# A change to a kernel

A Trainium2 kernel in raw Bass. Each change is traced through the code before it is run; then its result is given, and at the end why.

## The inputs

From the reference program:

~~~python
D_MODEL = 1024
BATCH = 1
SEQ = 256
DEPTH = 2
HEAD_DIM = 64
N_HEAD_SLOTS = D_MODEL // HEAD_DIM
MIX_WIDTH = N_HEAD_SLOTS * HEAD_DIM
HEADS_PER_MIXER = N_HEAD_SLOTS // 2
KV_HEADS = 2
GROUP = HEADS_PER_MIXER // KV_HEADS
HQ = HEADS_PER_MIXER * HEAD_DIM
KVW = KV_HEADS * HEAD_DIM
Q_BLOCK = 128
NSA_CMP_LEN = 32
NSA_CMP_STRIDE = 16
NSA_SEL_LEN = 64
NSA_SEL_TOP = 8
NSA_WINDOW = 512
NSA_FORCE = 1e4
SWA_WINDOW = 128
MOBA_BLOCK = 256
MOBA_TOP = 3
MOBA_Q_CHUNK = 32
REL_BUCKETS = 32
REL_MAX_DIST = 128
D_FF = ((8 * D_MODEL // 3 + 255) // 256) * 256
RMS_EPS = 1e-6
NEG = -1e30
AB_WIDTH = HQ + 6 * KVW + 3 * HEADS_PER_MIXER + HQ + 2 * KVW
CD_WIDTH = HQ + 2 * KVW + 3 * HQ
N_EVEN = (DEPTH + 1) // 2
N_ODD = DEPTH // 2
DEPTH_2 = 1
MIX_WIDTH_2 = D_MODEL
ATTN_WIDTH = MIX_WIDTH_2 // 2
N_Q_HEADS = ATTN_WIDTH // HEAD_DIM
N_KV_HEADS = 2
KV_WIDTH = N_KV_HEADS * HEAD_DIM
TOK_WIDTH = MIX_WIDTH_2 - ATTN_WIDTH
N_TOK_HEADS = TOK_WIDTH // HEAD_DIM
CHUNK = 128
def setup_inputs(seed=0):
    out = dict(first_inputs(seed))
    for name, value in second_inputs(seed + 1).items():
        if name != "x":
            out[name + "_2"] = value
    return out
def setup_inputs(seed=0):
    import zlib
    import numpy as np
    out = dict(_drawn_inputs(seed))
    spreads = {}
    factors = {'swa_sinks': 8.0,
     'b_ada_2': 5.744,
     'g_norm1_2': 5.083,
     'g_q_2': 8.0,
     'g_k_2': 8.0,
     'g_tok_v_2': 8.0,
     'b_s_2': 8.0,
     'g_attn_out_2': 7.397,
     'g_tok_out_2': 7.247,
     'g_norm2_2': 5.274,
     'b_conv_2': 8.0}
    for name, (base, spread) in spreads.items():
        noise = np.random.default_rng([zlib.crc32(name.encode()), seed]).standard_normal(out[name].shape)
        drawn = base * np.exp(spread * noise) if base else spread * noise
        out[name] = __import__('jax').numpy.asarray(drawn.astype(out[name].dtype))
    for name, factor in factors.items():
        out[name] = (out[name] * factor).astype(out[name].dtype)
    return out
~~~

## The kernel

This version passes the check below. Parts that the changes do not touch are left out, as marked.

~~~python
import math
from contextlib import ExitStack
import numpy as np
import concourse.bass as bass
from concourse import mybir
F32 = mybir.dt.float32
F32R = mybir.dt.float32r
ALU = mybir.AluOpType
ACT = mybir.ActivationFunctionType
AX = mybir.AxisListType.X
P = 128
D = 1024
KT = D // P
S = 256
QT = S // P
HD = 64
H = 8
G = 2
FF = 2816
FT = FF // P
REL = 32
NCMP, CLEN, CSTR = 15, 32, 16
EPS = 1e-6
BIG = 1e30
UW = 1024
COPIES = 16
# ... lines 27 to 33 left out
for _name, _n in (("ab", AB_UNITS), ("f0", FFN_UNITS), ("cd", CD_UNITS), ("f1", FFN_UNITS),
                  ("sb", SB_UNITS), ("f2", FFN_UNITS)):
    BASE[_name] = _p
    _p += _n
# ... lines 38 to 60 stand in the diff
JOBS = [job for n, job in enumerate(MODS) if n not in ON_TENSOR]
JOBS_END = {"start": len(JOBS)}
for _name, _parts in (("ab", ((1, SCALE), (1, SHIFT), (0, GATE))),
# ... lines 64 to 70 left out
    JOBS_END[_name] = len(JOBS)
JOBS_DONE = {(m, j // KT): d + 1 for d, (m, j) in enumerate(JOBS)}
def rel_bucket(dist):
    n = np.maximum(dist, 0)
    nf = np.maximum(n, 1).astype(np.float32)
    large = 16 + (np.log(nf / np.float32(16)) / np.float32(math.log(8.0)) * np.float32(16)).astype(np.int32)
    return np.where(n < 16, n, np.minimum(large, 31))
def shape_constants():
    c = np.zeros((P, CONST_COLS), np.float32)
    def put(name, a):
        at, n = CONST[name]
        a = np.asarray(a, np.float32).reshape(a.shape[0], -1)
        assert a.shape[1] == n, name
        c[:a.shape[0], at:at + n] = a
# ... lines 85 to 103 left out
    put("sin", np.sin(ang))
    tri = np.where(i[:, None] < i[None, :], 0.0, -BIG)
    put("stickmask", np.concatenate([tri, np.zeros((P, P)), tri], 1))
    q = np.arange(S)
# ... lines 108 to 114 stand in the diff
        for m in range(NCMP):
# ... lines 116 to 131 stand in the diff
    def inc(self, ins):
        ins.then_inc(self.sem, 1)
# ... lines 134 to 143 left out
def build_program(nc, A):
    with ExitStack() as ctx:
        def sb(name, shape, dt=F32):
            return ctx.enter_context(nc.sbuf_tensor(name, shape, dt))
        def sem(name):
            return ctx.enter_context(nc.semaphore(name))
# ... lines 150 to 156 left out
        crow = sb("crow", [P, 2, D])
        proj = sb("proj", [P, 13, S])
# ... lines 159 to 167 stand in the diff
        sn = sb("sn", [P, 2, 512])
        pr = sb("pr", [P, 2, 512])
        pt = sb("pt", [P, 2, 512])
        sq = sb("sq", [P, 2, 512])
        lnms = sb("lnms", [P, S])
        rstd = sb("rstd", [P, S])
# ... lines 174 to 177 left out
        con = sb("con", [P, CONST_COLS])
        par = sb("par", [P, PARAM_COLS])
# ... lines 180 to 198 left out
        bank = [ctx.enter_context(nc.psum_tensor(f"bank{i}", [P, 512], F32)) for i in range(8)]
        def const(name, rows=P):
            at, n = CONST[name]
            return con[0:rows, at:at + n]
        def param(name, rows=P):
# ... lines 204 to 210 stand in the diff
        cvec = param("c")
# ... lines 212 to 224 stand in the diff
        unit_used = [sem(f"unit_used{i}") for i in range(3)]
# ... lines 226 to 228 left out
        mod_used = sem("mod_used")
        c_landed = sem("c_landed")
# ... lines 231 to 236 stand in the diff
        wst_landed = sem("wst_landed")
        misc_psum = sem("misc_psum")
        misc_taken = sem("misc_taken")
# ... lines 240 to 242 left out
        rstd_ready = sem("rstd_ready")
# ... lines 244 to 247 left out
        crow_psum = sem("crow_psum")
        crow_ready = sem("crow_ready")
# ... lines 250 to 253 left out
        h_ready = sem("h_ready")
# ... lines 255 to 330 left out
        out_ready = sem("out_ready")
# ... lines 332 to 338 stand in the diff
        SCALED0 = {"cd": 0, "sb": 18}
# ... lines 340 to 342 left out
        AB_NUMBER = {e: n for n, e in enumerate(AB_PROJ)}
# ... lines 344 to 350 stand in the diff
            t, tiles = (s // 2, ((5, 2, 0), (5, 3, 1))[s % 2]) if s < 8 else (s - 8, (9, 4, 2))
# ... lines 352 to 371 left out
        cs = lnms[:, :]
# ... lines 373 to 431 left out
        start_slots += [modbuf[:, 0, :], proj_flat[:, 0:D], proj_flat[:, D:2 * D], strips_flat[:, D:2 * D],
# ... lines 433 to 439 stand in the diff
                return 16 * ((d - JOBS_END["start"]) // 2 + 1)
            return 16 * ((d - JOBS_END["ab"]) // 4 + 1)
        def job_buffer(d):
            if d < JOBS_END["start"]:
# ... lines 444 to 472 left out
        def bcast(ap, shape):
            return ap.broadcast_to(shape)
# ... lines 475 to 482 left out
        def _(sp):
# ... lines 484 to 493 left out
            def load_job(d):
# ... lines 495 to 498 left out
                else:
                    sp.wait_ge(unit_used[d - JOBS_END["start"]], 1)
                dst, landed, _ = job_buffer(d)
                sp.dma_start(dst, A["mods"][d + len(ON_TENSOR)]).then_inc(landed, 16)
            def load_start_job(q):
                if 11 <= q < 15:
                    sp.wait_ge(mod_used, q - 8)
                sp.dma_start(start_slots[q], A["mods"][q]).then_inc(start_full[q], 16)
            def load_start_unit(e):
                sp.dma_start(start_units[e], A["weights"][e]).then_inc(unit_full[e], 16)
            class Cursor:
                job = JOBS_END["start"]
            def jobs_upto(n):
# ... lines 512 to 555 stand in the diff
                if s == 6:
                    sp.dma_start(con[:, CONST_FIRST:], A["consts"][:, CONST_FIRST:]).then_inc(con_landed, 16)
                for e in AB_FILL[s]:
# ... lines 559 to 584 left out
            for e in range(4, SB_UNITS):
                load_unit(BASE["sb"] + e + RING)
                jobs_upto(JOBS_END["f1"] + min(KT, 2 * e // 3))
                if e == 4:
                    sp.dma_start(wst, A["w_s"]).then_inc(wst_landed, 16)
            ffn("f2")
            for b in range(4):
                sp.wait_ge(out_ready, b + 1)
                sp.dma_start(A["out"][:, 2 * b:2 * b + 2, :], tt[:, 2 * b:2 * b + 2, :]).then_inc(out_stored, 16)
            sp.wait_ge(out_stored, 64)
        @block.gpsimd
        def _(pool):
# ... lines 597 to 608 stand in the diff
            chain = Count(act_done)
            def link(ins):
                chain.inc(ins)
                act.wait_ge(chain.sem, chain.now())
# ... lines 613 to 615 left out
            def split_high(p, i=None):
# ... lines 617 to 625 left out
                nc.scalar.activation(wH[:, slot, :], raw[:, slot, :], ACT.Copy).then_inc(hi_ready[c], 1)
            def split_upto(n):
                while hi.at < min(n, N_UNITS):
                    split_high(hi.at)
                    hi.at += 1
            def norm_rstd(n):
                act.wait_ge(sq_used, 4 * n + 4)
                link(nc.scalar.activation(lnms[:, :], bank[6][:, 0:S], ACT.Ln, bias=epst[:, 0:1], scale=1.0 / D))
                nc.scalar.activation(rstd[:, :], lnms[:, :], ACT.Exp, scale=-0.5).then_inc(rstd_ready, 1)
            def squares(n, ready, src):
                if n > 0:
# ... lines 637 to 647 stand in the diff
                squares(n, lambda b: act.wait_ge(x_landed[b // 2], 16) if a == 0 else act.wait_ge(x_ready, KT * (a - 1) + 2 * b + 2),
                        lambda b: xfl[:, b * 512:(b + 1) * 512])
                norm_rstd(n)
            def first_row(k):
                act.wait_ge(xr_ready, k // 2 + 1)
                act.wait_ge(mod_used, ON_VECTOR.index(2 * k) + 1)
                if 2 * k + 1 in ON_TENSOR:
                    act.wait_ge(shift_psum, ON_TENSOR.index(2 * k + 1) + 1)
                    link(nc.scalar.activation(mv[:, 0, k:k + 1], bank[6][:, S:S + 1], ACT.Identity,
                                              bias=modb[:, 0, k:k + 1]))
                else:
                    act.wait_ge(mod_used, ON_VECTOR.index(2 * k + 1) + 1)
# ... lines 660 to 716 left out
            def ffn(phase, norm, a):
# ... lines 718 to 773 left out
                if phase == "f0":
                    act.wait_ge(c_landed, 32)
                    nc.scalar.activation(crow[:, 1, :], crow[:, 1, :], ACT.Silu).then_inc(csil_ready, 1)
                nc.scalar.preload_act_table_set("natural_log_exp_and_others")
# ... lines 778 to 786 stand in the diff
                nc.scalar.activation(pt[:, n, :], bank[(2, 7)[n]][:, :],
                                     ACT.Copy).then_inc(misc_taken if n else table_half, 1)
            first_high(0)
# ... lines 790 to 798 stand in the diff
                src, dst = ab_neg_tile(b), ab_prob_tile(b)
# ... lines 800 to 806 left out
                if b >= 16:
                    h = ab_head(b)
                    nc.scalar.activation(sinkx[:, h, :], nm[:, b, :], ACT.Exp,
                                         bias=param("sinks")[:, h:h + 1]).then_inc(sink_exp, 1)
            def ab_weigh(s):
                act.wait_ge(weights_ready, s + 1)
                for b in (2 * s, 2 * s + 1):
                    p = ab_prob_tile(b)[:, 0:P]
                    nc.scalar.activation(p, p, ACT.Copy, scale=sm[:, b, 0:1]).then_inc(weighed_first, 1)
            def ab_take_pt(b):
# ... lines 817 to 819 left out
                nc.scalar.activation(pt[:, b % 2, 0:384], ab_turn_bank(b)[:, 0:384], ACT.Copy).then_inc(pt_ready, 1)
            def ab_features_high(f):
# ... lines 822 to 825 left out
                dst = aH[:, f, :] if f < 4 else hH[:, f - 4, 0:S]
                nc.scalar.activation(dst, ab_o_bank(f)[:, 0:S], ACT.Copy).then_inc(fT_high, 1)
# ... lines 828 to 834 stand in the diff
            nc.scalar.activation(gwH[:, :, :].rearrange("p k n -> p (k n)"), param("wga"),
                                 ACT.Copy).then_inc(gw_ready, 1)
            ab_take(2)
            for q in range(QT):
                if q == 0:
                    act.wait_ge(v_psum, 1)
                else:
# ... lines 842 to 853 stand in the diff
                    ab_take_pt(2 * s - 4)
# ... lines 855 to 858 left out
                if s == 5:
                    act.wait_ge(pcT_psum, 1)
                    nc.scalar.activation(pcT, bank[3][:, 0:S].rearrange("p (q n) -> p q n", q=QT),
                                         ACT.Copy).then_inc(pcT_ready, 1)
# ... lines 863 to 885 left out
            def stick_log(h):
                act.wait_ge(zabs_ready, h + 1)
                link(nc.scalar.activation(stick_sp[h % 2], stick_sp[h % 2], ACT.Exp, scale=-1.0))
                nc.scalar.activation(stick_sp[h % 2], stick_sp[h % 2], ACT.Ln,
                                     bias=ones[:, 0:1]).then_inc(zlog_ready, 1)
# ... lines 891 to 920 left out
                nc.scalar.activation(tt[:, n % 2, :], unit_tile("sb", e), ACT.Square,
                                     bias=ucol[:, e % 2:e % 2 + 1]).then_inc(qk_sq, 1)
                finish_unit("sb", e, unit_tile("sb", e))
# ... lines 924 to 959 left out
                finish_unit("sb", e, unit_tile("sb", e), ACT.Gelu_apprx_tanh)
# ... lines 961 to 968 left out
            finish_unit("sb", 10, unit_tile("sb", 10))
# ... lines 970 to 1025 left out
        def _(dve):
            chain = Count(dve_done)
            def link(ins):
                chain.inc(ins)
                dve.wait_ge(chain.sem, chain.now())
# ... lines 1031 to 1041 left out
            def split_upto(n):
                while lo.at < min(n, N_UNITS):
                    split_low(lo.at)
                    lo.at += 1
# ... lines 1046 to 1066 left out
            def take(name):
                dve.wait_ge(misc_psum, misc[name] + 1)
            def taken(ins):
                ins.then_inc(misc_taken, 1)
# ... lines 1071 to 1087 left out
            def add_pair(n, b):
                buf = squares_buffer(n, b)
                dve.wait_ge(sq_ready, 4 * n + b + 1)
                V.tensor_tensor(buf[:, 0:S], buf[:, 0:S], buf[:, S:2 * S], ALU.add).then_inc(pair_ready, 1)
# ... lines 1092 to 1123 left out
            def take_unit(phase, e, scale=1.0):
# ... lines 1125 to 1131 left out
                if scale == 1.0:
                    ins = V.tensor_tensor(dst, src, rstd[:, :], ALU.mult)
                else:
                    ins = V.scalar_tensor_tensor(out=dst, in0=src, scalar=scale, in1=rstd[:, :], op0=ALU.mult, op1=ALU.mult)
# ... lines 1136 to 1164 left out
            def take_o(j, a0, col, signal=None):
                dve.wait_ge(pv_done, a0 + H)
                for q in range(QT):
                    dst = otok[:, q, col:col + 512].rearrange("p (h d) -> p h d", d=HD)
                    src = bank[2 * (j % 2) + q][:, :].rearrange("p (h d) -> p h d", d=HD)
                    ins = V.tensor_tensor(dst, src, bcast(rg[:, :, q:q + 1], [P, H, HD]), ALU.mult)
# ... lines 1171 to 1179 left out
            def ffn(phase, m):
# ... lines 1181 to 1185 left out
                def step(t):
# ... lines 1187 to 1201 left out
                    else:
# ... lines 1203 to 1210 left out
                        for n in range(2):
                            z = sq[:, t % 2, n * S:(n + 1) * S]
                            dst = pr[:, t % 2, n * S:(n + 1) * S]
# ... lines 1214 to 1217 left out
                        for n in range(2):
                            z = sq[:, t % 2, n * S:(n + 1) * S]
                            dst = pr[:, t % 2, n * S:(n + 1) * S]
                            ins = V.scalar_tensor_tensor(out=dst[:, 0:S - 1], in0=z[:, 1:S],
# ... lines 1222 to 1241 left out
                    step(t)
# ... lines 1243 to 1248 stand in the diff
            V.scalar_tensor_tensor(out=sc1[:, 0:4, :], in0=modb[:, 0:4, KT:2 * KT], scalar=1.0, in1=nw[:, :, 0],
                                   op0=ALU.add, op1=ALU.mult)
# ... lines 1251 to 1255 left out
            def first_norm(b):
                V.tensor_tensor(tt[:, 2 * b:2 * b + 2, :], x[:, 2 * b:2 * b + 2, :],
                                bcast(rstd[:, :].unsqueeze(1), [P, 2, S]), ALU.mult).then_inc(xr_ready, 1)
            def first_low(k):
# ... lines 1260 to 1267 stand in the diff
            jobs_upto(2)
# ... lines 1269 to 1275 left out
            jobs_upto(JOBS_END["start"])
            for k in range(2, 6):
                first_low(k)
# ... lines 1279 to 1290 stand in the diff
            split_upto(8)
            take("gates")
            taken(V.tensor_copy(gates_f, bank[7][0:24, 0:S]))
            split_upto(9)
            def compressed_input(e, n):
                dve.wait_ge(proj_done, e + 1)
                base_ap = proj[:, e, :]
                win = bass.AP(base_ap.tensor, base_ap.offset, [list(base_ap.ap[0]), [1, CLEN], [CSTR, NCMP]])
                V.tensor_tensor(pt[:, n, :].rearrange("p (l n) -> p l n", n=16)[:, :, 0:NCMP], win,
                                bcast(param("pe").unsqueeze(2), [P, CLEN, NCMP]), ALU.add).then_inc(kpe_ready, 1)
            def ab_neg(b):
                h, dst = ab_head(b), ab_neg_tile(b)
# ... lines 1303 to 1306 left out
                bk = ab_score_bank(b)
# ... lines 1308 to 1311 left out
            def ab_weigh(s):
                t, sums = ab_heads(s)[0], sm[:, 2 * s:2 * s + 2, :]
                if s < 8:
                    dve.wait_ge(prob_ready, 2 * s + 2)
                    link(V.reciprocal(sums, sums))
                    gates = gt[:, :, :].rearrange("p q (g t j) -> p t j g q", g=G, j=3)[:, t, 1 + s % 2]
                    ins = V.tensor_tensor(sums, sums, gates, ALU.mult)
# ... lines 1319 to 1331 left out
                V.tensor_tensor(low, ab_o_bank(f)[:, 0:S], high.bitcast(F32), ALU.subtract).then_inc(fT_ready, 1)
# ... lines 1333 to 1344 stand in the diff
                    ab_weigh(s - 1)
# ... lines 1346 to 1348 left out
                        ab_features_low(f)
# ... lines 1350 to 1355 stand in the diff
                    link(V.tensor_copy(kc[0:HD, 0, 0:NCMP], bank[7][0:HD, 0:NCMP]))
                    taken(V.tensor_copy(kc[HD:P, 1, 0:NCMP], bank[6][HD:P, 0:NCMP]))
# ... lines 1358 to 1362 left out
                if s == 2:
                    take("vrep")
                    rep = bank[7][:, 0:P].rearrange("p (g d) -> p g d", g=G)
                    for t in range(4):
                        hm = bcast(const("headmask").rearrange("p (g t) -> p t g", g=G)[:, t].unsqueeze(2), [P, G, HD])
                        ins = V.tensor_tensor(vcb(t).rearrange("p (g d) -> p g d", g=G), rep, hm, ALU.mult)
# ... lines 1369 to 1378 stand in the diff
                    s3 = cs.rearrange("p (r n) -> p r n", n=16)
                    link(V.tensor_reduce(cm[:, 0, :], s3, AX, ALU.min))
                    V.tensor_tensor(s3, s3, bcast(cm[:, 0, :].unsqueeze(2), [P, 16, 16]),
# ... lines 1382 to 1412 left out
            for e in range(18):
# ... lines 1414 to 1420 stand in the diff
                take_unit("cd", e, CD_SCALE[e])
                split_upto(base + e + 6)
# ... lines 1423 to 1522 left out
            link(V.tensor_scalar(qgain[:, 0:1], param("gqk")[:, 0:1], 0.125, None, ALU.mult))
# ... lines 1524 to 1529 left out
                        link(V.tensor_scalar(out, src, param("gqk")[:, 1:2], None, ALU.mult))
# ... lines 1531 to 1577 left out
            for q in range(QT):
                ins = V.tensor_tensor(otok[:, q, 0:512].rearrange("p (h d) -> p h d", d=HD),
# ... lines 1580 to 1612 left out
        def _(pe):
# ... lines 1614 to 1621 left out
            def misc_free(name):
                if misc[name] > 0:
                    pe.wait_ge(misc_taken, misc[name])
            def sum_square(n, b):
                if b == 0 and n >= 1:
                    pe.wait_ge(rstd_ready, n)
# ... lines 1628 to 1634 stand in the diff
                mm(bank[6][:, 0:S], ones, buf[:, 0:S], start=(b == 0), stop=False, skip_group_check=True)
                mm(bank[6][:, 0:S], ones, buf[:, S:2 * S], start=False, stop=(b == 3),
# ... lines 1637 to 1652 left out
            def first_pair(p0, outs, a, width):
# ... lines 1654 to 1657 left out
                for k in range(KT):
                    pe.wait_ge(h_ready, KT * a + k + 1)
                    for e in range(2):
                        cols = slice(k * P, (k + 1) * P)
# ... lines 1662 to 1739 left out
            def keep_clock(bk, n):
                for _ in range(n):
                    mm(bk[:, 384:512], ident, ones, start=True, stop=True, skip_group_check=True)
# ... lines 1743 to 1788 left out
            def scores(a, h, qtile, ktile):
                r = slice((h // 4) * HD, (h // 4 + 1) * HD)
                q, k = proj[r, qtile + h % 4, :], proj[r, ktile, :]
                bk = bank[4 + slot_of(a)]
# ... lines 1793 to 1802 left out
            def first_columns(e, k):
                if k == 0:
                    pe.wait_ge(unit_full[e], 16)
                pe.wait_ge(row_ready, k + 1)
                last = mm(proj_bank("ab", e)[:, 0:S], start_units[e][:, k * P:(k + 1) * P], tt[:, k, :],
                          start=(k == 0), stop=(k == KT - 1), skip_group_check=True)
                if k == KT - 1:
                    last.then_inc(unit_used[e], 1)
            def first_values(k):
                if k == 0:
                    for e in range(3, 6):
                        pe.wait_ge(unit_full[e], 16)
                cols = slice(k * P, (k + 1) * P)
                for q in range(QT):
                    out = bank[q][:, 0:384].rearrange("p (c n) -> p c n", c=3)
                    row = tt[:, k, q * P:(q + 1) * P]
                    if q == 0 or k < KT - 1:
                        last = mm(out, row, start_values[:, :, cols], start=(k == 0), stop=(k == KT - 1),
                                  skip_group_check=True)
                        if k == KT - 1:
                            last.then_inc(v_psum, 1)
                    else:
                        for c in range(3):
# ... lines 1826 to 1866 stand in the diff
                for l in range(CLEN):
                    for g in range(G):
# ... lines 1869 to 1877 left out
                last.then_inc(misc_psum, 1)
# ... lines 1879 to 1892 left out
            def ab_scores(s):
                t, qt, kt, _ = ab_heads(s)
# ... lines 1895 to 1917 left out
            def ab_pv(s):
                t, _, _, vcol = ab_heads(s)
# ... lines 1920 to 1927 left out
                cols = [slice(i * HD, (i + 1) * HD) for i in range(2)]
# ... lines 1929 to 1940 left out
            def ab_out(e):
# ... lines 1942 to 1949 left out
                for m in range(KT):
                    last = three(bank[2 + m // 2][:, (m % 2) * S:(m % 2 + 1) * S], wH[:, slot, m * P:(m + 1) * P],
                                 wL[:, slot, m * P:(m + 1) * P], high, low, kt == 0 and m % 2 == 0, kt == 7)
# ... lines 1953 to 1978 stand in the diff
                if s == 3:
                    misc_free("cscore")
# ... lines 1981 to 1987 left out
                    last.then_inc(misc_psum, 1)
# ... lines 1989 to 2025 left out
            def stick_z(h):
                r = slice((h % 2) * HD, (h % 2 + 1) * HD)
                q, k = proj[r, 5 + h // 2, :], proj[r, 9 + h // 2, :]
                bk = bank[5]
                if h >= 1:
                    pe.wait_ge(zabs_ready, h)
# ... lines 2032 to 2038 stand in the diff
                    pe.wait_ge(proj_done, PROJ0["cd"] + 15)
# ... lines 2040 to 2062 left out
            def stick_suffix(h):
# ... lines 2064 to 2066 left out
                bk, w = bank[7], stick_sp[h % 2]
# ... lines 2068 to 2226 left out
def kernel(**inputs):
# ... lines 2228 to 2250 left out
    wga = w[:, cuts["ga"]:cuts["ga"] + 24]
# ... lines 2252 to 2278 left out
    params = np.zeros((P, PARAM_COLS), np.float32)
    def put(name, v, rows=P, at=0):
        c0 = PARAM[name][0] + at
        params[:rows, c0:c0 + v.shape[1]] = v
# ... lines 2283 to 2290 left out
    put("gout", tiles(a["g_attn_out_2"][0]))
    put("gout", tiles(a["g_tok_out_2"][0]), at=4)
    put("gqk", np.tile(a["g_q_2"][0], 2)[:, None])
    put("gqk", np.tile(a["g_k_2"][0], 2)[:, None], at=1)
    put("gtokv", np.tile(a["g_tok_v_2"], (P, 1)))
    put("sinks", np.tile(a["swa_sinks"], (P, 1)))
    put("pe", np.tile(a["nsa_cmp_pe"][0].T, (2, 1)))
    put("wga", wga.reshape(KT, P, 24).transpose(1, 0, 2).reshape(P, -1))
    cw = np.concatenate([a["w_conv_2"][0], a["b_conv_2"]], 0)
    cw = cw.reshape(4, 2, FT, P).transpose(3, 2, 1, 0)
# ... lines 2301 to 2326 stand in the diff
                                                a["nsa_cmp_wv"][0].transpose(1, 0, 2)])),
# ... lines 2328 to 2330 left out
    aps = {n: nc.dram_tensor(f"in_{n}", v.shape, F32, kind="ExternalInput").ap() for n, v in arrays.items()}
    aps["table"] = nc.dram_tensor("bias_table", (P, 1024), F32, kind="Internal").ap()
    aps["out"] = nc.dram_tensor("out_dram", (P, KT, S), F32, kind="ExternalOutput").ap()
# ... lines 2334 to 2337 left out
~~~

## The check

Each version is built for the chip and then run in the instruction-level simulator with its race detector on. The run must end, and the outputs must be finite and agree with the reference within bounds. A version can fail by a data race, a semaphore race, a deadlock, NaN or inf, wrong values, a read of memory that it has not written, or a refusal by the build. The simulator fills memory that was never written with NaN and refuses most reads of bytes that still belong to an earlier tile. The race detector takes semaphore waits and drains, with what follows from them, as order. Queue order serves between TensorE's matmuls and transposes, except in the row-tile case below; on another engine it does not order a compute instruction's write after an earlier compute instruction's read, whatever the distance. It also counts as data races, when nothing orders them, two engines on one PSUM bank and 32-partition quadrant, reads included; two matmuls from different row tiles of one tiling mode into one bank and quadrant; and two Pool instructions in which different Q7 cores both read or both write the same 16 partitions, the cores being counted from each operand's start partition. A wait on an engine's compute instruction covers its earlier compute instructions. Most reads of SBUF or PSUM bytes last written under another tensor's name are refused, padding included.

## Change 1, to the kernel above

~~~diff
--- before.py
+++ after.py
@@ -38,23 +38,22 @@
 N_UNITS = _p
 CONST = {}
 _c = 0
-for _name, _n in (("ident", P), ("ones", P), ("cmpmask", QT * 16), ("rowvalid", QT), ("select", P), ("headmask", H),
+for _name, _n in (("ident", P), ("ones", P), ("rowvalid", QT), ("select", P), ("headmask", H),
                   ("blockones", P), ("rot", P), ("tri", P), ("neg1", P), ("cos", S), ("sin", S),
                   ("stickmask", 3 * P)):
     CONST[_name] = (_c, _n)
     _c += _n
 CONST_COLS = _c
-CONST_START = CONST["cmpmask"][0]
 CONST_FIRST = CONST["blockones"][0]
 PARAM = {}
 _c = 0
 for _name, _n in (("c", KT), ("modb", 6 * 24), ("normw", 11 * KT), ("sinks", H),
-                  ("relblock", 32), ("wga", KT * 24), ("pe", CLEN), ("gout", 8), ("gqk", 2),
+                  ("wga", KT * 24), ("pe", CLEN), ("gout", 8), ("gqk", 2),
                   ("gtokv", HD), ("conv", FT * 8), ("bs", 4 * P)):
     PARAM[_name] = (_c, _n)
     _c += _n
 PARAM_COLS = _c
-PARAM_FIRST = PARAM["relblock"][0]
+PARAM_FIRST = PARAM["wga"][0]
 SHIFT, SCALE, GATE = range(3)
 MODS = [(0, part * KT + k) for k in range(KT) for part in (SCALE, SHIFT)]
 ON_TENSOR = [2 * KT - 1]
@@ -108,7 +107,6 @@
     n = np.arange(16)
     dist = q[:, None] - (CSTR * n + CLEN - 1)[None]
     ok = (dist >= 0) & (n < NCMP)[None]
-    put("cmpmask", np.where(ok, 0.0, BIG).reshape(QT, P, 16).transpose(1, 0, 2))
     put("rowvalid", ok.any(1).astype(np.float32).reshape(QT, P).T)
     sel = np.zeros((NCMP, P), np.float32)
     for h in range(H):
@@ -116,16 +114,12 @@
             sel[m, h * 16 + m] = 1.0
     put("select", sel)
     put("headmask", (i[:, None] // 16 == np.arange(H)[None]).astype(np.float32))
-    hot = np.zeros((4, REL, 4, S), np.float32)
-    for m in range(NCMP):
-        hot[m % 4, rel_bucket(dist[:, m]), m // 4, q] = 1.0
-    hot_cmp = hot.reshape(P, 4 * S)
     far = 255 - np.arange(512)
-    rel = np.zeros((REL + 2, 768), np.float32)
+    rel = np.zeros((REL + 2, 512), np.float32)
     rel[rel_bucket(far), np.arange(512)] = -1.0
-    rel[REL, 0:512] = far < 0
-    rel[REL + 1, 0:512] = far >= 128
-    return c, hot_cmp, rel
+    rel[REL] = far < 0
+    rel[REL + 1] = far >= 128
+    return c, rel
 class Count:
     def __init__(self, sem):
         self.sem, self.n, self.i, self.per = sem, 0, None, 0
@@ -159,9 +153,8 @@
         cw_values = [t.rearrange("p (l e) -> p l e", e=HD)
                      for t in (proj[:, 9:13, :].rearrange("p a s -> p (a s)"), modbuf[:, 3, :])]
         vt = sb("vt", [P, QT, 5, P])
-        strips = sb("strips", [P, 8, S, 2])
-        wst = strips[:, 0:2, :, :].rearrange("p a s j -> p (a s j)").rearrange("p (h c) -> p h c", h=H)
-        bc = sb("bc", [P, QT, 16, H])
+        strips = sb("strips", [P, 4, S, 4])
+        wst = strips[:, 0, :, :].rearrange("p s j -> p (s j)").rearrange("p (h c) -> p h c", h=H)
         otok = sb("otok", [P, QT, D])
         tt = otok[:, :, :].rearrange("p q (k s) -> p (q k) s", s=S)
         cw = otok[:, :, :].rearrange("p q n -> p (q n)").rearrange("p (l e) -> p l e", e=HD)
@@ -204,7 +197,7 @@
             at, n = PARAM[name]
             return par[0:rows, at:at + n]
         def strip(n, cols=slice(0, S)):
-            return strips[:, n // 2, cols, n % 2]
+            return strips[:, n // 4, cols, n % 4]
         ident, ones = const("ident"), const("ones")
         normw = param("normw").rearrange("p (n k) -> p n k", k=KT)
         modb = param("modb").rearrange("p (m j) -> p m j", j=24)
@@ -212,13 +205,12 @@
         conv = param("conv").rearrange("p (t c) -> p t c", c=8)
         xfl = x[:, :, :].rearrange("p k s -> p (k s)")
         ttf = tt.rearrange("p k s -> p (k s)")
-        rel = strips[0:REL + 2, 0:2, :, :].rearrange("p a s j -> p (a s j)")[:, 0:768]
-        hot_cmp = proj[:, 9:13, :].rearrange("p a s -> p (a s)")
+        rel = strips[0:2 * (REL + 2), 0, :, :].rearrange("p s j -> p (s j)")[:, 0:S + 4 * P]
         par_landed = sem("par_landed")
         con_landed = sem("con_landed")
         x_landed = [sem(f"x_landed{i}") for i in range(2)]
         rel_landed = sem("rel_landed")
-        hot_landed = sem("hot_landed")
+        cs_ready = sem("cs_ready")
         raw_full = [sem(f"raw_full{i}") for i in range(RING)]
         hi_ready = [sem(f"hi_ready{i}") for i in range(3)]
         lo_ready = [sem(f"lo_ready{i}") for i in range(3)]
@@ -231,6 +223,7 @@
         shift_psum = sem("shift_psum")
         kc_zero = sem("kc_zero")
         cw_landed = sem("cw_landed")
+        cwv_landed = sem("cwv_landed")
         table_half = sem("table_half")
         table_out = sem("table_out")
         strips_landed = sem("strips_landed")
@@ -332,7 +325,7 @@
         out_stored = sem("out_stored")
         PAIRED = [0, 1, 3, 5, 7, 10]
         NORMS = ["A0", "B0", "A1", "B1", "A2", "B2", "A3", "B3", "A4", "A5", "A6"]
-        MISC = ["table", "bc", "gates", "gatesT", "cmpk", "cmpv", "vrep", "cscore"]
+        MISC = ["table", "gates", "gatesT", "cmpk", "cmpv", "vrep", "cscore"]
         misc = {name: i for i, name in enumerate(MISC)}
         PROJ0 = {"ab": 0, "cd": 13, "sb": 31}
         NPROJ = {"ab": 13, "cd": 18, "sb": 14}
@@ -344,7 +337,7 @@
         AB_STEPS = 15
         AB_FILL = [[8], [9], [10], [], [11], [12], [13], [14], [15], [16], [17], [18], [19, 20], [21, 22], [23]]
         def ab_split(s):
-            return min(29, max(e for fill in AB_FILL[:s + 1] for e in fill) + 5)
+            return min(29, 10 + 2 * s, max(e for fill in AB_FILL[:s + 1] for e in fill) + 5)
         def ab_jobs(s):
             return min(JOBS_END["ab"], JOBS_END["start"] + (24 * (s + 1) + 13) // 14)
         def ab_heads(s):
@@ -433,7 +426,7 @@
                         strips_flat[:, 2 * D:3 * D], raw[:, 2, :], raw[:, 3, :], raw[:, 4, :], raw[:, 5, :],
                         strips_flat[:, 3 * D:4 * D]]
         raw_freed = [1, 2, 12, 13, 14, 15]
-        warm = rstd[:, 0:P]
+        warm = con[:, CONST_FIRST:CONST_FIRST + P]
         ON_VECTOR = [n for n in range(2 * KT) if n not in ON_TENSOR]
         def job_value(d):
             if d < JOBS_END["ab"]:
@@ -512,44 +505,40 @@
                 while Cursor.job < n:
                     load_job(Cursor.job)
                     Cursor.job += 1
-            sp.dma_start(par[:, 0:PARAM_FIRST], A["params"][:, 0:PARAM_FIRST]).then_inc(par_landed, 16)
             sp.dma_start(crow[0:1, 1, :], A["c"][0:1, :]).then_inc(c_landed, 16)
-            sp.dma_start(con[:, 0:CONST_START], A["consts"][:, 0:CONST_START]).then_inc(con_landed, 16)
-            sp.dma_start(rel, A["rel"]).then_inc(rel_landed, 16)
             for half in range(2):
                 ks = slice(half * KT // 2, (half + 1) * KT // 2)
                 sp.dma_start(x[:, ks, :], A["xT"][:, ks, :]).then_inc(x_landed[half], 16)
+            sp.dma_start(par[:, 0:PARAM_FIRST], A["params"][:, 0:PARAM_FIRST]).then_inc(par_landed, 16)
+            sp.dma_start(rel, A["rel"]).then_inc(rel_landed, 16)
             load_start_job(0)
+            load_start_job(1)
             load_start_unit(0)
-            load_start_job(1)
             load_start_unit(1)
+            load_start_job(2)
+            load_start_job(3)
             load_start_job(15)
-            load_start_job(2)
-            load_start_unit(2)
-            load_start_job(3)
-            for e in range(3, 6):
+            for e in range(2, 6):
                 load_start_unit(e)
             for q in range(4, 15):
                 load_start_job(q)
             load_unit(6)
-            sp.dma_start(hot_cmp, A["hot_cmp"]).then_inc(hot_landed, 16)
             sp.dma_start(par[:, PARAM_FIRST:], A["params"][:, PARAM_FIRST:]).then_inc(par_landed, 16)
-            sp.dma_start(con[:, CONST_START:CONST_FIRST], A["consts"][:, CONST_START:CONST_FIRST]).then_inc(con_landed, 16)
+            sp.dma_start(con[:, 0:CONST_FIRST], A["consts"][:, 0:CONST_FIRST]).then_inc(con_landed, 16)
             load_unit(7)
             load_unit(8)
             load_unit(9)
+            sp.wait_ge(h_ready, KT)
             sp.wait_ge(unit_used[2], 2)
-            sp.wait_ge(h_ready, KT)
             for g in range(G):
                 sp.dma_start(cw[g * HD:(g + 1) * HD], A["cmp_w"][0]).then_inc(cw_landed, 16)
             for p in range(10, 12):
                 load_unit(p)
             jobs_upto(JOBS_END["start"] + 2)
-            sp.wait_ge(misc_psum, misc["bc"] + 1)
             for n in range(2):
                 for g in range(G):
                     sp.dma_start(cw_values[n][g * HD:(g + 1) * HD],
-                                 A["cmp_w"][1][:, n * CLEN // 2:(n + 1) * CLEN // 2]).then_inc(cw_landed, 16)
+                                 A["cmp_w"][1][:, n * CLEN // 2:(n + 1) * CLEN // 2]).then_inc(cwv_landed, 16)
             for p in range(12, 14):
                 load_unit(p)
             for s in range(AB_STEPS):
@@ -597,12 +586,14 @@
             nc.gpsimd.memset(warm, 1.0).then_inc(warm_ready, 1)
             nc.gpsimd.memset(kc[:, :, :], 0.0).then_inc(kc_zero, 1)
             nc.gpsimd.memset(epst[:, :], EPS).then_inc(eps_ready, 1)
+            pool.wait_ge(rstd_ready, 1)
+            nc.gpsimd.memset(cs, BIG).then_inc(cs_ready, 1)
             pool.wait_ge(table_out, 16)
-            pool.wait_ge(mod_used, JOBS_END["start"])
+            pool.wait_ge(mod_used, 11)
             pool.wait_ge(shift_psum, 1)
             for a in (0, 4, 1, 5, 2, 6, 3, 7):
-                diag = bass.AP(A["table"].tensor, 2 * (P - 1 - a),
-                               [[8 * 1024 - 2 * 8, COPIES], [1024, 8], [1, 2 * S]])
+                diag = bass.AP(A["table"].tensor, 4 * (P - 1 - a),
+                               [[8 * 1024 - 4 * 8, COPIES], [2048, 4], [1, 4 * S]])
                 pool.dma_start(strips[a:P:8].rearrange("p a s j -> p a (s j)"), diag).then_inc(strips_landed, 16)
         @block.scalar
         def _(act):
@@ -637,11 +628,6 @@
                     act.wait_ge(sq_used, 4 * n)
                 for b in range(4):
                     ready(b)
-                    if n == 0 and b % 2 == 1:
-                        half = b // 2
-                        act.wait_ge(crow_psum, half + 1)
-                        nc.scalar.activation(crow[:, 0, half * 512:(half + 1) * 512], bank[(3, 5)[half]][:, :],
-                                             ACT.Copy).then_inc(crow_ready, 1)
                     nc.scalar.activation(squares_buffer(n, b), src(b), ACT.Square).then_inc(sq_ready, 1)
             def norm_a(a):
                 n = NORMS.index(f"A{a}")
@@ -778,9 +764,9 @@
                 if norm is not None:
                     norm_b(norm, phase)
             nc.scalar.preload_act_table_set("natural_log_exp_and_others")
-            act.wait_ge(par_landed, 16)
             act.wait_ge(eps_ready, 1)
             norm_a(0)
+            act.wait_ge(par_landed, 16)
             first_row(0)
             act.wait_ge(misc_psum, misc["table"] + 1)
             for n in range(2):
@@ -790,9 +776,10 @@
             for k in range(1, 7):
                 first_row(k)
                 first_high(k)
-            act.wait_ge(table_half, 1)
-            act.wait_ge(misc_taken, misc["table"] + 1)
-            act.dma_start(A["table"], pt[:, :, :].rearrange("p a b -> p (a b)")).then_inc(table_out, 16)
+                if k == 4:
+                    act.wait_ge(table_half, 1)
+                    act.wait_ge(misc_taken, misc["table"] + 1)
+                    act.dma_start(A["table"], pt[:, :, :].rearrange("p a b -> p (a b)")).then_inc(table_out, 16)
             first_row(7)
             first_high(7)
             def ab_exp(b):
@@ -828,7 +815,7 @@
             def ab_take(e):
                 n = AB_NUMBER[e]
                 take_proj("ab", e, proj[:, AB_TILE[n], :], -0.125 if AB_TILE[n] >= 5 else 1.0)
-            split_upto(7)
+            split_upto(8)
             for e in range(2):
                 ab_take(e)
             act.wait_ge(par_landed, 32)
@@ -842,12 +829,10 @@
                     wait_unit(act, 5)
                 nc.scalar.activation(vt[:, q, 0:3, :], bank[q][:, 0:384].rearrange("p (c n) -> p c n", c=3),
                                      ACT.Copy).then_inc(vab_ready, 1)
-            split_upto(10)
             ab_take(6)
-            split_upto(11)
+            split_upto(9)
             act.wait_ge(misc_psum, misc["gatesT"] + 1)
             nc.scalar.activation(small[:, 0:48], bank[7][:, 0:48], ACT.Exp, scale=-1.0).then_inc(misc_taken, 1)
-            split_upto(12)
             ab_take(7)
             for s in range(AB_STEPS):
                 if 2 <= s <= 9:
@@ -1243,6 +1228,10 @@
                 lo.at = base + 3 * FT + 4
                 if phase != "f2":
                     split_upto(base + 3 * FT + 5)
+            for half in range(2):
+                dve.wait_ge(crow_psum, half + 1)
+                V.tensor_copy(crow[:, 0, half * 512:(half + 1) * 512], bank[(3, 5)[half]][:, :]).then_inc(crow_ready, 1)
+                add_pair(0, half)
             dve.wait_ge(par_landed, 16)
             link(V.tensor_scalar(nsink[:, :], param("sinks"), -1.0, None, ALU.mult))
             nw = normw[:, 0:8, :].rearrange("p (m n) k -> p m n k", n=2)
@@ -1260,8 +1249,8 @@
                 dve.wait_ge(hH_ready, k + 1)
                 V.tensor_tensor(hL[:, k, 0:S], tt[:, k, :], hH[:, k, 0:S].bitcast(F32),
                                 ALU.subtract).then_inc(h_ready, 1)
-            for b in range(4):
-                add_pair(0, b)
+            add_pair(0, 2)
+            add_pair(0, 3)
             jobs_upto(1)
             dve.wait_ge(rstd_ready, 1)
             first_norm(0)
@@ -1279,12 +1268,6 @@
             split_upto(7)
             first_low(6)
             first_low(7)
-            take("bc")
-            dve.wait_ge(con_landed, 32)
-            link(V.tensor_scalar(bc[:, :, :, :].rearrange("p q n h -> p (q n h)"), bank[2][:, 0:S], -1.0, None,
-                                 ALU.mult))
-            cmask = bcast(const("cmpmask").rearrange("p (q n) -> p q n", q=QT).unsqueeze(3), [P, QT, 16, H])
-            taken(V.tensor_tensor(bc[:, :, :, :], bc[:, :, :, :], cmask, ALU.add))
             dve.wait_ge(gw_ready, 1)
             V.tensor_tensor(gwL[:, :, :].rearrange("p k n -> p (k n)"), param("wga"),
                             gwH[:, :, :].rearrange("p k n -> p (k n)").bitcast(F32), ALU.subtract).then_inc(gw_ready, 1)
@@ -1333,12 +1316,10 @@
             dve.wait_ge(table_out, 16)
             dve.wait_ge(par_landed, 32)
             compressed_input(0, 0)
-            compressed_input(1, 1)
-            split_upto(11)
             dve.wait_ge(misc_taken, misc["gatesT"] + 1)
             link(V.tensor_scalar(small[:, 0:48], small[:, 0:48], 1.0, None, ALU.add))
             link(V.reciprocal(gt[:, :, :].rearrange("p q n -> p (q n)"), small[:, 0:48]))
-            split_upto(12)
+            dve.wait_ge(con_landed, 16)
             dve.wait_ge(strips_landed, 16 * (P // COPIES))
             for s in range(AB_STEPS):
                 if 1 <= s <= 12:
@@ -1350,6 +1331,8 @@
                 if s < 12:
                     ab_neg(2 * s)
                     ab_neg(2 * s + 1)
+                if s == 0:
+                    compressed_input(1, 1)
                 if s == 1:
                     take("cmpk")
                     dve.wait_ge(kc_zero, 1)
@@ -1369,10 +1352,13 @@
                     taken(ins)
                 if s == 3:
                     take("cscore")
+                    dve.wait_ge(cs_ready, 1)
                     for q in range(QT):
-                        dst = cs[:, q * P:(q + 1) * P].rearrange("p (g t n) -> p g t n", g=G, n=16)
-                        src = bank[7][:, q * P:(q + 1) * P].rearrange("p (t g n) -> p g t n", g=G, n=16)
-                        bias = bc[:, q].rearrange("p n (g t) -> p g t n", g=G)
+                        n = (7, NCMP)[q]
+                        dst = cs[:, q * P:(q + 1) * P].rearrange("p (g t n) -> p g t n", g=G, n=16)[:, :, :, 0:n]
+                        src = bank[7][:, q * P:(q + 1) * P].rearrange("p (t g n) -> p g t n", g=G, n=16)[:, :, :, 0:n]
+                        at = (1 - q) * P + CLEN - 1
+                        bias = strips[:, 0:G, at:S:CSTR, :].rearrange("p g n t -> p g t n")
                         ins = V.tensor_tensor(dst, src, bias, ALU.add)
                         taken(ins) if q == QT - 1 else link(ins)
                     dve.wait_ge(misc_taken, misc["cscore"] + 1)
@@ -1414,7 +1400,7 @@
                 if e == 16:
                     neg_scores(24, MOBA_ORDER[0])
                 if e == 17:
-                    dve.wait_ge(con_landed, 48)
+                    dve.wait_ge(con_landed, 32)
                     stick_in(0)
                     values(VALUES["cd"][16])
                     break
@@ -1628,7 +1614,7 @@
                 buf = squares_buffer(n, b)
                 if n in PAIRED:
                     pe.wait_ge(pair_ready, 4 * PAIRED.index(n) + b + 1)
-                    mm(bank[6][:, 0:S], ones, buf[:, 0:S], start=(b == 0), stop=(b == 3),
+                    mm(bank[6][:, 0:S], warm if n == 0 else ones, buf[:, 0:S], start=(b == 0), stop=(b == 3),
                        skip_group_check=True).then_inc(sq_used, 1)
                     return
                 pe.wait_ge(sq_ready, 4 * n + b + 1)
@@ -1826,41 +1812,46 @@
                             mm(out[:, c], row, start_values[:, c, cols], start=False, stop=True,
                                skip_group_check=True).then_inc(unit_used[c], 1)
             pe.wait_ge(warm_ready, 1)
-            for _ in range(5):
-                mm(bank[0][:, 384:512], warm, warm, start=True, stop=True, skip_group_check=True)
-            pe.wait_ge(con_landed, 16)
+            def keep_warm(bk, n):
+                for _ in range(n):
+                    mm(bk[:, 384:512], warm, warm, start=True, stop=True, skip_group_check=True)
+            keep_warm(bank[0], 5)
             pe.wait_ge(c_landed, 16)
             for half in range(2):
-                mm(bank[(3, 5)[half]][:, :], const("ones", 1), crow[0:1, 1, half * 512:(half + 1) * 512], start=True, stop=True,
+                mm(bank[(3, 5)[half]][:, :], warm[0:1, :], crow[0:1, 1, half * 512:(half + 1) * 512], start=True, stop=True,
                    skip_group_check=True).then_inc(crow_psum, 1)
             norm_sums("A0")
             pe.wait_ge(rel_landed, 16)
             for half in range(2):
-                out = bank[(2, 7)[half]][:, :].rearrange("p (n j) -> p n j", j=2)
-                for j in range(2):
-                    last = mm(out[:, :, j], rel[:, 512 + j * P:512 + (j + 1) * P], rel[:, half * S:(half + 1) * S], start=True, stop=True,
+                out = bank[(2, 7)[half]][:, :].rearrange("p (n j) -> p n j", j=4)
+                for j in range(4):
+                    last = mm(out[:, :, j], rel[:, S + j * P:S + (j + 1) * P], rel[:, half * P:(half + 1) * P], start=True, stop=True,
                               skip_group_check=True)
             last.then_inc(misc_psum, 1)
-            keep_clock(bank[0], 2)
+            keep_warm(bank[0], 4)
             pe.wait_ge(par_landed, 16)
             for e in range(2):
                 first_columns(e, 0)
+            keep_warm(bank[0], 4)
             pe.wait_ge(rstd_ready, 1)
             shift_product(15)
-            first_columns(2, 0)
-            keep_clock(bank[0], 3)
-            for e in range(3):
+            for e in range(2):
                 first_columns(e, 1)
-            first_values(0)
-            first_values(1)
-            misc_free("bc")
-            keep_clock(bank[2], 6)
+            for k in range(2):
+                first_columns(2, k)
+            for k in range(2):
+                first_values(k)
+            misc_free("gates")
+            keep_warm(bank[2], 3)
             for k in range(2, KT):
                 for e in range(3):
                     first_columns(e, k)
                 first_values(k)
             def compress(name, n):
-                pe.wait_ge(cw_landed, 32 if n == 0 else 96)
+                if n == 0:
+                    pe.wait_ge(cw_landed, 32)
+                else:
+                    pe.wait_ge(cwv_landed, 64)
                 pe.wait_ge(kpe_ready, n + 1)
                 misc_free(name)
                 win = pt[:, n, :].rearrange("p (l n) -> p l n", n=16)
@@ -1953,26 +1944,19 @@
                     if kt == 7 and m in (1, 3, 5):
                         last.then_inc(y_ready, 1)
                 last.then_inc(unit_used[e % 3], 1)
-            pe.wait_ge(hot_landed, 16)
-            pe.wait_ge(par_landed, 32)
-            hot = hot_cmp.rearrange("p (g q) -> p g q", g=4)
-            for q in range(QT):
-                for g in range(4):
-                    last = mm(bank[2][:, q * P + g * 32:q * P + (g + 1) * 32], hot[:, g, q * P:(q + 1) * P],
-                              param("relblock"), start=True, stop=True, skip_group_check=True)
-            last.then_inc(misc_psum, 1)
             ab_project(6)
+            misc_free("gates")
             pe.wait_ge(gw_ready, 2)
             for k in range(KT):
                 last = three(bank[7][0:24, 0:S], gwH[:, k], gwL[:, k], hH[:, k, 0:S], hL[:, k, 0:S], k == 0, k == KT - 1)
             last.then_inc(misc_psum, 1)
             ab_project(7)
             misc_free("gatesT")
+            pe.wait_ge(con_landed, 16)
             for q in range(QT):
                 last = nc.tensor.transpose(bank[7][:, q * 24:(q + 1) * 24], gates_f[:, q * P:(q + 1) * P],
                                            const("ident", 24)[:, 0:24])
             last.then_inc(misc_psum, 1)
-            pe.wait_ge(con_landed, 32)
             for s in range(AB_STEPS):
                 if s < 12:
                     ab_scores(s)
@@ -2032,7 +2016,7 @@
                 mm(bk[:, 0:S], k[:, 0:P], q, start=True, stop=True, skip_group_check=True)
                 mm(bk[:, S:3 * P], k[:, P:S], q[:, P:S], start=True, stop=True,
                    skip_group_check=True).then_inc(z_psum, 1)
-            pe.wait_ge(con_landed, 48)
+            pe.wait_ge(con_landed, 32)
             base = BASE["cd"]
             for e in range(18):
                 if e == 16:
@@ -2301,26 +2285,25 @@
     put("conv", cw.reshape(P, -1))
     bs = a["b_s_2"][0].reshape(4, 2, P)
     put("bs", np.repeat(bs.transpose(1, 0, 2), HD, 0).reshape(P, -1))
-    blk = np.zeros((4, REL, 4, H), np.float32)
-    for n in range(4):
-        blk[n, :, n, :] = a["rel_table"][:, :H]
-    put("relblock", blk.reshape(P, 32))
     matrices = [*a["mod_w"].reshape(4, D, MW), a["w_ada_2"][0][:, 0:MW], a["w_ada_2"][0][:, MW:]]
     mods = np.zeros((len(MODS), P, D), np.float32)
     for n, (m, j) in enumerate(MODS):
         cols = matrices[m][:, j * P:(j + 1) * P]
         mods[n] = cols.reshape(KT, P, P).transpose(1, 0, 2).reshape(P, D) if n in ON_TENSOR else cols.T
-    consts, hot_cmp, rel = shape_constants()
+    consts, far = shape_constants()
     heads_of = np.concatenate([a["rel_table"], np.full((1, 16), BIG, np.float32),
-                               np.repeat(np.float32([[0.0, BIG]]), 8, 1)], 0).reshape(REL + 2, 8, 2)
-    rel[:, 512:] = np.tile(heads_of.transpose(0, 2, 1)[:, :, None, :], (1, 1, COPIES, 1)).reshape(REL + 2, 2 * P)
+                               np.repeat(np.float32([[0.0, BIG]]), 8, 1)], 0).reshape(REL + 2, 4, 4)
+    rel = np.zeros((2, REL + 2, S + 4 * P), np.float32)
+    for n in range(2):
+        rel[n, :, 0:S] = far[:, n * S:(n + 1) * S]
+        rel[n, :, S:].reshape(REL + 2, 4, COPIES, 4, 2)[:, :, :, :, n] = heads_of.transpose(0, 2, 1)[:, :, None, :]
+    rel = rel.reshape(2 * (REL + 2), S + 4 * P)
     arrays = {
         "weights": units,
         "mods": mods,
         "c": np.stack([a["c"][0], a["c_2"][0]]),
         "params": params,
         "consts": consts,
-        "hot_cmp": hot_cmp,
         "rel": rel,
         "xT": np.ascontiguousarray(a["x"][0].T.reshape(KT, P, S).transpose(1, 0, 2)),
         "cmp_w": np.ascontiguousarray(np.stack([a["nsa_cmp_wk"][0].transpose(1, 0, 2),
~~~

### Trace

1. Hunks in order.
- `cmpmask`, `CONST_START`, `relblock`, `hot_cmp`, `bc` go; `PARAM_FIRST` becomes the `wga` column; `shape_constants` returns `c, rel`, with `rel` (34, 512).
- `strips` becomes [P, 4, S, 4]; `wst`, `strip()` and `rel` follow; `rel` is 68 partitions by 768 columns.
- Semaphores: `hot_landed` goes; `cs_ready` and `cwv_landed` come. MISC loses "bc". `ab_split` gains `10 + 2 * s`.
- `warm` moves from `rstd` to `con[:, CONST_FIRST:CONST_FIRST + P]`.
- SP: new load order; `con` arrives in two DMAs; the `misc_psum` wait for "bc" goes.
- Pool: a memset of `cs` (= `lnms`), `mod_used` 11, a new `diag`.
- ACT: crow copies go, `par_landed` moves after `norm_a(0)`, the table DMA moves to k == 4, splits change.
- DVE: crow copies, the "bc" block goes, `compressed_input(1, 1)` moves into step 0, new score bias.
- PE: `warm` replaces `ones` early, table matmuls with j of 4, reordered first products, waits renumbered.
- Host: new `rel` packing.

2. Do the packing and the table agree? `rel[n, :, S:].reshape(34, 4, COPIES, 4, 2)` only splits the last axis of a sliced array, so it is a view and the assignment lands. Column S + j*128 + copy*8 + a*2 + n holds `heads_of[r, a*4+j]`, and only in row block n. The matmul contracts 68 rows, so output partition copy*8 + a*2 + n, bank `half`, column c*4 + j, receives head 4a+j at distance index n*256 + half*128 + c. In DRAM, row pairs form 2048 contiguous elements: copy*8192 + a*2048 + index*4 + j. The host and device layouts match.

3. Does `diag` read it right? Partition p = a + 8c needs start index 127 - p, which is offset 4*(127-a) - 32c + 8192c. The step `8 * 1024 - 4 * 8` gives exactly that. Smallest in-block offset: a=7, c=15, 4*120 - 480 = 0. Largest: 508 + 1023 = 1531, below 2048. The last block ends below 131072. The destination is [16, 4, 1024], as is the source. `strip(n)` uses n//4, n%4, matching 4a+j.

4. Is the compressed bias the same number as before? Strip entry (p, s) has far = 255 - (127-p+s) = 128+p-s. The query is 128q+p and the wanted distance is 128q+p-16n-31, so s = (1-q)*128 + 31 + 16n, which is `at` with step `CSTR`.
- q=0: 159 to 255, ceil(97/16) = 7 entries.
- q=1: 31 to 255, ceil(225/16) = 15 entries.

These equal `(7, NCMP)[q]`. For q=0 the largest valid n is (127-31)//16 = 6, so the omitted ones are all invalid and hold BIG. Heads are g*4+t, as `strips[:, 0:G, ...]` gives; the window row is zero for heads 0 to 7. The sign is -table plus BIG where far < 0, as the old `bc` was. Rows with nothing valid hold BIG throughout; the minimum stays finite and `rowvalid` handles them.

5. Who writes the rest of `cs` before the minimum reads it? `memset(cs, BIG)` on Pool, after `rstd_ready` 1. That semaphore is on the Exp that reads `lnms`, so norm 0 has finished with it. DVE waits `cs_ready` 1 before writing. Could Pool wait for ever? The eps memset is issued before it, and norm 0 needs nothing later from Pool. No cycle there.

6. Is `warm` safe inside `con`? PE waits `warm_ready`. The first DMA covers `0:CONST_FIRST`, disjoint. The second, at s == 6, overwrites `warm`; SP has passed `unit_used[2]` ≥ 2, met by the last `first_values(7)` matmul, after every `warm` matmul on PE. `norm_sums("A0")` uses `warm` for n == 0, and the K=1 product uses `warm[0:1, :]`; both are fp32 ones. So the overwrite follows the last read.

7. Does anything read `ident` or `ones` before they land? The early `keep_clock` calls became `keep_warm`. The gatesT transpose has `pe.wait_ge(con_landed, 16)` just before it; DVE waits 16 before its steps. The old 48 becomes 32 for two DMAs. Can the second DMA's increments meet the wait for 16? It is issued after the fills of steps 0 to 5, which need splits from DVE steps that follow both engines' waits. The body of `shift_product` is left out.

8. Crow copies on DVE: PE writes banks 3 and 5 and increments `crow_psum`. DVE copies half 0, then `add_pair(0, 0)`, copies half 1, then `add_pair(0, 1)`. PE's norm sums wait for `pair_ready`, which covers the earlier copies, so later PE writes into 3 and 5 are ordered. While DVE reads bank 3, PE can be only in bank 5. `crow_ready` still counts 2. ACT no longer needs `crow_psum`, and DVE finishes pairs 2 and 3 after `par_landed`: no cycle.

9. Strips overwrite. The start slots end with index 15 at `strips_flat[:, 3 * D:4 * D]`, so counting back `2 * D:3 * D` is 10 and `D:2 * D` is 9. `mod_used` ≥ 11 covers jobs 0 to 10; `shift_psum` covers slot 15; `table_out` follows the PE reads of `rel`. Lowering 15 to 11 therefore drops only jobs in `raw`.

10. `keep_warm` clears bits with start=True. On bank 0 it runs between `first_columns(e, 0)` and `(e, 1)`, where the passing kernel also ran `keep_clock(bank[0], 3)` amid those open groups; values in bank 0 have not started. On bank 2 it follows `misc_free("gates")`, `misc_taken` ≥ 1, put on ACT's second table copy, which also covers its first copy, from bank 2. Bank 7 for the gates has the same wait. No collision.

11. MISC counts: table 0, gates 1, gatesT 2, cmpk 3. Takes and increments follow that order: ACT table, DVE gates, ACT exp, DVE cmpk. The counts run without a gap.

12. Removed `misc_psum` wait on SP: it guarded `hot_cmp` in `proj[:, 9:13]`, now gone. `h_ready` ≥ 8 and `unit_used[2]` ≥ 2 put the start jobs and products before the `cw_values` DMAs. Four DMAs give `cwv_landed` 64, two give `cw_landed` 32; `compress` waits for exactly these.

13. Splits and deadlock. `ab_split`: s=0 10, s=1 12, s=2 14, s=3 15. If step 0 projects unit 8, it was split by `split_upto(9)`; unit 9 is split in step 0, unit 10 in step 1. ACT's unit 12 uses slot 0, freed by `ab_project(6)`, which needs only unit 6. SP's loads 12 and 13 need splits 6 and 7, done earlier. `compressed_input(1, 1)` follows `ab_neg(0)` and `ab_neg(1)`, which need only `ab_scores(0)`. Where PE calls `compress("cmpv", 1)` is left out, but it precedes nothing DVE needs in step 0, as `ab_scores(s)` opens the step.

14. `par_landed`: ACT's wait for 16 now comes after `norm_a(0)`. The second DMA is issued after `mod_used` 6, hence after DVE saw the full 16, so mixed increments cannot stand in. `wga` readers: ACT waits 32, and DVE follows `gw_ready` 1.

15. Weighing: no fault is found in the printed lines. The riskiest new access is the strided `strips` bias under the partly written `cs`; `dve.wait_ge(strips_landed, ...)` and `dve.wait_ge(cs_ready, 1)` close it. The remaining risk is unseen lines that use early constants. The forecast is a pass.

Verdict before the run: it passes the check (chance of passing: 82 in 100).

### Result

The version passed the check. It also gave the right result on a Trainium2 chip.

## Why change 1 passed

A near version failed with a semaphore race:

~~~text
SemaphoreRace: PE (I-5377) waits for semaphore $147 cw_landed >= 32, which can be met by SP (I-95) (incremented it to 16), SP (I-96) (incremented it to 32) and also by SP (I-107) (incremented it to 80), SP (I-108) (incremented it to 96): on hardware the wait may pass after either.
~~~

From that version to this one:

~~~diff
--- before.py
+++ after.py
@@ -224,4 +224,5 @@
         kc_zero = sem("kc_zero")
         cw_landed = sem("cw_landed")
+        cwv_landed = sem("cwv_landed")
         table_half = sem("table_half")
         table_out = sem("table_out")
@@ -538,5 +539,5 @@
                 for g in range(G):
                     sp.dma_start(cw_values[n][g * HD:(g + 1) * HD],
-                                 A["cmp_w"][1][:, n * CLEN // 2:(n + 1) * CLEN // 2]).then_inc(cw_landed, 16)
+                                 A["cmp_w"][1][:, n * CLEN // 2:(n + 1) * CLEN // 2]).then_inc(cwv_landed, 16)
             for p in range(12, 14):
                 load_unit(p)
@@ -1848,5 +1849,8 @@
                 first_values(k)
             def compress(name, n):
-                pe.wait_ge(cw_landed, 32 if n == 0 else 96)
+                if n == 0:
+                    pe.wait_ge(cw_landed, 32)
+                else:
+                    pe.wait_ge(cwv_landed, 64)
                 pe.wait_ge(kpe_ready, n + 1)
                 misc_free(name)
~~~

The weakest place is the count that lets `compress` read `cw`. SP issues two DMAs for the key weights and later four for the value weights. In the near version all six incremented `cw_landed`, while PE waited for 32.

The message names the trouble: PE's wait "can be met by" I-95 and I-96 (to 16 and 32) "and also by" I-107 and I-108 (to 80 and 96). The latter are increments of the later group, so the wait did not prove that the key weights had landed.

The rule comes from that message. The Trainium skill's DMA page agrees: a DMA's semaphore counts up to 16 engines that finish independently, and two DMAs in flight on one semaphore can satisfy a threshold before the first has landed.

This version sends the four value DMAs to `cwv_landed`. `pe.wait_ge(cw_landed, 32)` now needs all of 2 × 16, and `pe.wait_ge(cwv_landed, 64)` all of 4 × 16, so neither can be met by a part.

The passing kernel before the change had the shared count and also `sp.wait_ge(misc_psum, misc["bc"] + 1)` ahead of the value DMAs. The printed lines do not show that this wait was its protection: by the order of `MISC`, PE signalled "bc" before `compress` waited for the key weights.

The trace in hindsight. Step 12 came nearest: it recounted "Four DMAs give `cwv_landed` 64, two give `cw_landed` 32". It did not ask why the two groups needed separate semaphores, though steps 7 and 14 asked whether a later DMA's increments could stand in on `con_landed` and `par_landed`.

Recounted and right: offsets 0 and 1531 in step 3, 7 and 15 entries in step 4, splits 10, 12, 14, 15 in step 13.

Step 10 rests on the bank choice of `proj_bank`, and step 13 on `load_unit` and the split bodies, all left out. The pass settles their doubts about races, deadlock and values for the simulator; the chip run separately gave the right result.

To carry over. When a change removes a wait that stood between two groups of DMAs, check whether both groups increment one semaphore on which a consumer waits for the first group's count alone; a semaphore per group makes that count unambiguous.
